# A change to a kernel

A Trainium2 kernel in raw Bass. Each change is traced through the code before it is run; then its result is given, and at the end why.

## The inputs

From the reference program:

~~~python
D_MODEL = 1024
BATCH = 1
SEQ = 256
DEPTH = 1
D_MIX = D_MODEL
ATT_HEADS = 8
HEAD_DIM = 64
D_ATT = ATT_HEADS * HEAD_DIM
CONV_GROUPS = 8
D_CONV = D_MIX - D_ATT
CONV_WIDTH = 31
Q_BLOCK = 128
N_EXPERTS = 32
TOP_K = 4
D_FF = 1024
SWIGLU_LIMIT = 7.0
SWIGLU_ALPHA = 1.702
RMS_EPS = 1e-6
LN_EPS = 1e-5
MASK_VALUE = -1e30
D_IN = 3 * D_ATT + ATT_HEADS + 2 * D_CONV
kernel_name = "hybrid_fox_conformer_moe_layer"
_drawn_inputs = setup_inputs
def setup_inputs(seed: int = 0) -> dict:
    key = jax.random.key(seed)
    ks = jax.random.split(key, 20)
    f32 = jnp.float32
    nrm = lambda k, shape, s: jax.random.normal(k, shape, f32) * s
    return {
        "x": nrm(ks[0], (BATCH, SEQ, D_MODEL), 1.0),
        "norm_mix_g": 1.0 + nrm(ks[1], (D_MODEL,), 0.02),
        "w_in": nrm(ks[2], (D_MODEL, D_IN), D_MODEL ** -0.5),
        "b_f": jax.random.uniform(ks[3], (ATT_HEADS,), f32, 1.0, 5.0),
        "b_glu": nrm(ks[4], (2 * D_CONV,), 0.02),
        "w_dw": nrm(ks[5], (CONV_WIDTH, D_CONV), CONV_WIDTH ** -0.5),
        "b_dw": nrm(ks[6], (D_CONV,), 0.02),
        "ln_g": 1.0 + nrm(ks[7], (D_CONV,), 0.02),
        "ln_b": nrm(ks[8], (D_CONV,), 0.02),
        "w_out": nrm(ks[9], (D_MIX, D_MODEL), D_MIX ** -0.5),
        "norm_ffn_g": 1.0 + nrm(ks[10], (D_MODEL,), 0.02),
        "w_router": nrm(ks[11], (D_MODEL, N_EXPERTS), D_MODEL ** -0.5),
        "b_router": nrm(ks[12], (N_EXPERTS,), 0.01),
        "w_gu": nrm(ks[13], (N_EXPERTS, D_MODEL, 2 * D_FF), D_MODEL ** -0.5),
        "b_gu": nrm(ks[14], (N_EXPERTS, 2 * D_FF), 0.02),
        "w_down": nrm(ks[15], (N_EXPERTS, D_FF, D_MODEL), D_FF ** -0.5),
        "b_down": nrm(ks[16], (N_EXPERTS, D_MODEL), 0.02),
        "norm_final_g": 1.0 + nrm(ks[17], (D_MODEL,), 0.02),
    }
def setup_inputs(seed=0):
    import zlib
    import numpy as np
    out = dict(_drawn_inputs(seed))
    spreads = {}
    factors = {'b_gu': 5.555, 'b_down': 6.379, 'norm_final_g': 2.869}
    for name, (base, spread) in spreads.items():
        noise = np.random.default_rng([zlib.crc32(name.encode()), seed]).standard_normal(out[name].shape)
        drawn = base * np.exp(spread * noise) if base else spread * noise
        out[name] = __import__('jax').numpy.asarray(drawn.astype(out[name].dtype))
    for name, factor in factors.items():
        out[name] = (out[name] * factor).astype(out[name].dtype)
    return out
~~~

## The kernel

This version passes the check below. Parts that the changes do not touch are left out, as marked.

~~~python
from contextlib import ExitStack
import concourse.bass as bass
import numpy as np
from concourse import mybir
F32 = mybir.dt.float32
BF16 = mybir.dt.bfloat16
I32 = mybir.dt.int32
U32 = mybir.dt.uint32
ALU = mybir.AluOpType
ACT = mybir.ActivationFunctionType
AX = mybir.AxisListType
P = 128
TOP_K = 4
# ... lines 14 to 19 left out
SENTINEL = 3e38
# ... lines 21 to 23 left out
BLOCK = 512
CAP = 64
def hybrid_layer(nc, x, norm_mix_g, w_in, b_f, b_glu, w_dw, b_dw, ln_g, ln_b, w_out, norm_ffn_g,
                 w_router, b_router, w_gu, b_gu, w_down, b_down, norm_final_g, out):
    _, SEQ, D = x.shape
    HEADS = b_f.shape[0]
# ... lines 30 to 33 left out
    E = w_router.shape[1]
    D_FF = w_down.shape[1]
    TB = SEQ // P
    KB = D // P
    CB = D_CONV // P
    FB = D_FF // P
    HALF = D // 2
# ... lines 41 to 48 left out
    PIECE_SLOT = {"glu_a": 2, "glu_g": 3, "q": 4, "k": 5, "v": 6, "out_conv": 9, "out_att": 10}
# ... lines 50 to 98 left out
    GROUPS = [(0, [0, 1, 2, 3]), (0, [4, 5, 6, 7])] + [(1, [h, h + 1]) for h in range(0, HEADS, 2)]
    with ExitStack() as ctx:
        def sb(name, shape, dt):
            return ctx.enter_context(nc.sbuf_tensor(name, shape, dt))
        def sem(name):
            return ctx.enter_context(nc.semaphore(name))
# ... lines 105 to 107 left out
        def blocks(first, n=1):
            return main[:, first * BLOCK:(first + n) * BLOCK]
# ... lines 110 to 113 left out
        hn = [blocks(6, 2), blocks(10, 2)]
        h_t = [blocks(at, 2).rearrange("p (k t) -> p k t", k=KB) for at in (8, 0)]
# ... lines 116 to 122 left out
        tok_t = blocks(0).rearrange("p (k c) -> p k c", k=KB)
# ... lines 124 to 137 left out
        wf_sb = unit(16)[:, 7 * SEQ:8 * SEQ].rearrange("p (k h) -> p k h", k=KB)
        count_i = unit(16)[:, 6 * SEQ:7 * SEQ].bitcast(I32)
        v_sb = blocks(0, 2).rearrange("p (s n) -> p s n", s=TB)
# ... lines 141 to 143 left out
        channel_sum = ln_s[:, 1, :]
        conv_y = blocks(10, 2).rearrange("p (c t) -> p c t", c=CB)
        att_y = blocks(12, 2).rearrange("p (c t) -> p c t", c=CB)
# ... lines 147 to 152 stand in the diff
        lent = sb("lent", [P, 2, BLOCK], F32)
        bgu_rows = sb("bgu_rows", [P, HALF], F32)
        bgu_wide = spare[:, :]
        assert 4 * E == P
        extra_sel = lent[:, 0, 0:4 * CAP].rearrange("p (u h c) -> p u h c", u=2, h=2)
        gates_t = extra_sel[0:E, :, :, :].rearrange("p u h c -> p (u h c)")
        ident = sb("ident", [P, P], F32)
        ident_b = lent[:, 1, 4 * CAP + P // 2:4 * CAP + P].bitcast(BF16)
        causal = lent[:, 1, 4 * CAP:4 * CAP + P // 2].bitcast(BF16)
        upto = sb("upto", [P, P], BF16)
        ones_b = sb("ones_b", [P, P], BF16)
        mean_w = unit(15)[:, 5 * SEQ - P:5 * SEQ]
        count = sb("count", [P, SEQ], F32)
# ... lines 166 to 172 stand in the diff
        stat = sb("stat", [P, 16], F32)
        amax = lent[:, 1, 456:480].rearrange("p (g n) -> p g n", n=4)
        asum = lent[:, 1, 480:504].rearrange("p (g n) -> p g n", n=4)
        assert len(GROUPS) == 6 and HEADS == 8 and TB * (E + 8 - TOP_K) == 72
        logits = sb("logits", [P, TB, E + 8 - TOP_K], F32)
        others = lent[:, 1, 384:384 + TB * (E + 8 - TOP_K)].rearrange("p (t e) -> p t e", t=TB)
# ... lines 179 to 189 stand in the diff
        weighted = lent[:, 1, 0:4 * CAP].rearrange("p (t c) -> p t c", t=TB)
        resid = ctx.enter_context(nc.psum_tensor("resid", [P, TB, D], F32))
        work = ctx.enter_context(nc.psum_tensor("work", [P, 4, 512], F32))
        GATE_BANK, UP_BANK, TURN_BANK, OUT_BANK = range(4)
        S_BANKS, T_BANK, O_BANK = (2, 3, 1, 2, 1, 2), 3, 0
        def act_bank(n):
            return TURN_BANK if isinstance(n, int) and n < E - 1 else GATE_BANK
        x_in = [sem(f"x_in{t}") for t in range(TB)]
        vecs_in, dw_in, wf_in, bf_in = sem("vecs_in"), sem("dw_in"), sem("wf_in"), sem("bf_in")
        bgu_in, router_in, final_gain_in = sem("bgu_in"), sem("router_in"), sem("final_gain_in")
        bdown_in, decay_in, result_out = sem("bdown_in"), sem("decay_in"), sem("result_out")
        glu_in = [{name: sem(f"{name}_in{half}") for name in PIECES[:2]} for half in range(2)]
        piece_in = {name: sem(f"{name}_in") for name in PIECES[2:]}
        load_full = [sem(f"load_full{s}") for s in range(LOAD_SEMS)]
        units_used, spare_in = sem("units_used"), sem("spare_in")
        up_spare_in, down_spare_in = sem("up_spare_in"), sem("down_spare_in")
        BDOWN_EXPERT = 4
        ident_step, ident_ready, consts_step, consts_ready = sem("ident_step"), sem("ident_ready"), sem("consts_step"), sem("consts_ready")
        count_step, count_ready, aug_zeroed = sem("count_step"), sem("count_ready"), sem("aug_zeroed")
        pads_ready = sem("pads_ready")
        x_squared, x_mean, x_root, x_scale, xn_ready = sem("x_squared"), sem("x_mean"), sem("x_root"), sem("x_scale"), sem("xn_ready")
        vecs_turned, cols_ready, xn_turned, xnt_ready, x_added = sem("vecs_turned"), sem("cols_ready"), sem("xn_turned"), sem("xnt_ready"), sem("x_added")
        xnt_acted, resid_opened = sem("xnt_acted"), sem("resid_opened")
        wf_zeroed, f_sum_ready, f_done, f_copied, taps_turned = sem("wf_zeroed"), sem("f_sum_ready"), sem("f_done"), sem("f_copied"), sem("taps_turned")
        proj_done, proj_copied, u_ready = sem("proj_done"), sem("proj_copied"), sem("u_ready")
        taps_started, tap_done, fg_step, decay_exp, decay_ready = sem("taps_started"), sem("tap_done"), sem("fg_step"), sem("decay_exp"), sem("decay_ready")
        mean_done, centred, squared, squares_summed, var_done, var_ready, root_ready = sem("mean_done"), sem("centred"), sem("squared"), sem("squares_summed"), sem("var_done"), sem("var_ready"), sem("root_ready")
        ln_step, normed, swish_sig, conv_ready = sem("ln_step"), sem("normed"), sem("swish_sig"), sem("conv_ready")
        scores_done, max_step, max_ready, exp_done, sum_step, probs_ready = sem("scores_done"), sem("max_step"), sem("max_ready"), sem("exp_done"), sem("sum_step"), sem("probs_ready")
        probs_turned, probs_t_ready, att_done, att_copied = sem("probs_turned"), sem("probs_t_ready"), sem("att_done"), sem("att_copied")
# ... lines 220 to 229 stand in the diff
        gate_clamped, up_clamped, sig_ready, glu_ready, act_ready = sem("gate_clamped"), sem("up_clamped"), sem("sig_ready"), sem("glu_ready"), sem("act_ready")
        act_turned, act_t_ready, y_ready, scattered = sem("act_turned"), sem("act_t_ready"), sem("y_ready"), sem("scattered")
        y_last, extra_sel_ready, bgu_ready = sem("y_last"), sem("extra_sel_ready"), sem("bgu_ready")
        o_squared, o_mean, o_root, o_scale, result_ready = sem("o_squared"), sem("o_mean"), sem("o_root"), sem("o_scale"), sem("result_ready")
        o_gained, last_ready = sem("o_gained"), sem("last_ready")
        last_half_ready = sem("last_half_ready")
        FIRST = 2
        OPS = TAPS - FIRST + 2
        BANK_OF = {n: (n - 1) % 4 for n in range(1, 10)} | {10: 1, 11: 0}
# ... lines 239 to 245 stand in the diff
            return ring[:, s * SLOT:(s + 1) * SLOT]
        def slot_of_piece(name):
            return chunk(PIECE_SLOT[name])
# ... lines 249 to 263 left out
        def _(sp):
            for t in range(TB):
                sp.dma_start(x_sb[:, t, :], x[0, t * P:(t + 1) * P, :]).then_inc(x_in[t], 16)
            at = 0
            for vec, n in ((norm_mix_g, KB), (b_glu, 2 * CB), (b_dw, CB), (ln_g, CB), (ln_b, CB)):
                sp.dma_start(vec_rows[at:at + n, :], vec.rearrange("(a p) -> a p", p=P)).then_inc(vecs_in, 16)
                at += n
            sp.dma_start(gain_rows, norm_ffn_g.rearrange("(m q) -> m q", q=4 * P)).then_inc(vecs_in, 16)
            sp.dma_start(dw_rows, w_dw).then_inc(dw_in, 16)
            for half in range(2):
                for name in PIECES[:2]:
                    c = PIECE_COLS[name] + 256 * half
                    src = w_in[:, c:c + 256].rearrange("(k p) n -> p k n", p=P)
                    sp.dma_start(piece(name)[:, :, 256 * half:256 * half + 256], src).then_inc(glu_in[half][name], 16)
            for name in PIECES[2:]:
                if name.startswith("out"):
                    first = D_ATT if name == "out_conv" else 0
                    src = w_out[first:first + HALF, :].rearrange("(k p) n -> p k n", p=P)
# ... lines 282 to 284 left out
                sp.dma_start(piece(name), src).then_inc(piece_in[name], 16)
                if name == "q":
                    for h in range(2):
                        sp.dma_start(bgu_wide[2 * E * h:2 * E * (h + 1), :], b_gu.rearrange("e (r n) -> (e r) n", n=D_FF)).then_inc(bgu_in, 16)
            released_slots = {ROWS_SLOT: ((vecs_turned, 1), (taps_turned, 1)),
                        PIECE_SLOT["glu_a"]: ((proj_done, 5),), PIECE_SLOT["glu_g"]: ((proj_done, 5),), PIECE_SLOT["q"]: ((proj_done, 7),),
# ... lines 291 to 297 stand in the diff
                return weight_rows(e, u, size)
            def weight_rows(e, u, size):
                if u < UP_UNITS:
# ... lines 301 to 304 left out
            def ring_rows(first, size, rows):
                return ring[:, unit_at(first) * UNIT:(unit_at(first) + size) * UNIT].rearrange("p (b n) -> p b n", b=rows)
            def load(k):
                for first, size in pieces(k):
                    from_ = rows_of(first, size)
                    sp.dma_start(ring_rows(first, size, from_.shape[1]), from_).then_inc(load_full[k % LOAD_SEMS], 16)
            def load_spare_row(b):
                sp.dma_start(spare_rows[b], rows_of(ROW_SPARE, 1)[:, b, :]).then_inc(spare_in, 16)
            def load_up_spare():
                sp.wait_ge(part_pool, 1)
                sp.wait_ge(logits_done, 1)
                for bank in range(2):
# ... lines 317 to 323 stand in the diff
            for k, (first, size) in enumerate(LOADS):
                if first >= UNITS * E:
# ... lines 326 to 328 left out
                if first >= LAP_END:
                    sp.wait_ge(units_used, used_for(first + size - 1))
                elif first in released:
                    for used in released[first]:
                        sp.wait_ge(*used)
                load(k)
                if first == FIRST_LAP[2 * CONV_SLOT]:
                    sp.wait_ge(bgu_ready, 2)
# ... lines 337 to 341 left out
            sp.wait_ge(units_used, used_for(GAIN_PLACE))
            sp.dma_start(final_gain, norm_final_g.partition_broadcast(P)).then_inc(final_gain_in, 16)
            def extra(e, r, o):
                sp.wait_ge(units_used, o * UNITS + UNITS * E)
                for k, (first, size) in enumerate(LOADS):
                    if first >= UNITS * E:
                        from_ = weight_rows(e, first - UNITS * E, size)
                        sp.dma_start(ring_rows(first, size, from_.shape[1]), from_).then_inc(load_full[k % LOAD_SEMS], 16)
            extras(sp, extra, experts_over(sp))
            for n in range(HALVES):
                t, half = n // 2, slice(n % 2 * HALF, (n % 2 + 1) * HALF)
# ... lines 353 to 359 left out
        def _(pool):
# ... lines 361 to 382 left out
            nc.gpsimd.memset(place[:, :, E:E + 1], 0.0).then_inc(count_ready, 1)
            nc.gpsimd.memset(logits[:, :, E:E + 8 - TOP_K], SENTINEL).then_inc(sentinels_ready, 1)
# ... lines 385 to 394 left out
            pool.wait_ge(aug_zeroed, 3)
            nc.gpsimd.memset(q_aug[96:P, :, :], 0.0).then_inc(aug_zeroed, 1)
# ... lines 397 to 402 stand in the diff
                pool.wait_ge(o_gained, h + 1)
                nc.gpsimd.tensor_scalar(result[:, 0, half], result[:, 0, half], stat[:, 10:11], None, ALU.mult).then_inc(result_ready, 1)
        @block.scalar
        def _(act):
            act.wait_ge(wf_zeroed, 1)
            act.dma_start(wf_sb[:, :, 0:HEADS], w_in[:, F_COL:F_COL + HEADS].rearrange("(k p) n -> p k n", p=P)).then_inc(wf_in, 16)
            act.dma_start(bf_col[:, :], b_f.rearrange("(a b) -> a b", b=1)).then_inc(bf_in, 16)
            def mean_square(src, junk, into, done):
                nc.scalar.activation(junk, src, ACT.Square, accum_out=into).then_inc(done, 1)
            act.wait_ge(ident_ready, 1)
            nc.scalar.activation(stat[:, 15:16], ident[:, 0:1], ACT.Sqrt)
            for t in range(TB):
# ... lines 415 to 417 left out
                nc.scalar.activation(stat[:, 4 + t:5 + t], stat[:, 2 + t:3 + t], ACT.Sqrt).then_inc(x_root, 1)
            act.wait_ge(vecs_turned, 1)
            nc.scalar.activation(cols[:, :], work[:, 3, 0:36], ACT.Copy).then_inc(cols_ready, 1)
# ... lines 421 to 427 left out
            for t in range(TB):
                nc.scalar.activation(resid[:, t, :], x_sb[:, t, :], ACT.Copy).then_inc(x_added, 1)
            act.dma_start(wr_sb[:, :, :].rearrange("p (m b) n -> p m (b n)", b=4), w_router.rearrange("(m p b) n -> p m (b n)", p=P, b=4)).then_inc(router_in, 16)
# ... lines 431 to 472 left out
            for h in range(2):
                rows = slice(2 * E * h, 2 * E * (h + 1))
# ... lines 475 to 491 left out
            def copy_output(qb):
                act.wait_ge(att_done, 2 if qb == 0 else len(GROUPS))
                nc.scalar.activation(att_y[:, :, qb * P:(qb + 1) * P], work[:, O_BANK, :].rearrange("p (k t) -> p k t", k=4),
                                     ACT.Copy).then_inc(att_copied, 1)
# ... lines 496 to 502 left out
            for c in range(CB):
                act.wait_ge(normed, c + 1)
                nc.scalar.activation(ln_tmp[:, c, :], conv_y[:, c, :], ACT.Sigmoid,
                                     bias=cols[:, LN_B + c:LN_B + c + 1]).then_inc(swish_sig, 1)
            copy_values(11)
            exps(2)
            exps(3)
            copy_output(0)
# ... lines 511 to 528 stand in the diff
            act.wait_ge(conv_ready, CB)
            mean_square(hn[0], squares_junk[0], stat[:, 8:9], h_squared)
# ... lines 531 to 544 stand in the diff
                act.wait_ge(gates_turned, 1)
                nc.scalar.activation(gates_t, work[0:E, TURN_BANK, 0:SEQ], ACT.Copy).then_inc(gates_t_ready, 1)
            def load_bdown():
# ... lines 548 to 552 left out
            def copy_act(n):
                act.wait_ge(act_turned, n + 1)
                to = last_act_flat if isinstance(n, int) and n == E - 1 else act_t_flat
                nc.scalar.activation(to, work[:, act_bank(n), :], ACT.Copy).then_inc(act_t_ready, 1)
            def copy_scatter(pair, buffer, rows, scattered_before):
# ... lines 558 to 560 left out
                nc.scalar.activation(scatter_sb[buffer][0:rows, :], work[0:rows, TURN_BANK, 0:TB * P], ACT.Copy).then_inc(scatter_ready, 1)
# ... lines 562 to 597 left out
            for t in range(TB):
                for h in range(2):
                    act.wait_ge(scattered, total * (HALVES * (SEQ // CAP - 1)) + (HALVES * (PAIRS - 1) + 2 * t + h + 1))
# ... lines 601 to 603 left out
                nc.scalar.activation(stat[:, 8 + t:9 + t], stat[:, 6 + t:7 + t], ACT.Sqrt).then_inc(o_root, 1)
# ... lines 605 to 610 left out
        def _(dve):
            V = nc.vector
            def inv_rms(n, src, mid, into, squared_sem, mean_sem, root_sem, scale_sem, roots_before=0):
                dve.wait_ge(squared_sem, n + 1)
                V.tensor_scalar(mid[0], src, 1.0 / D, RMS_EPS, ALU.mult, ALU.add).then_inc(mean_sem, 1)
# ... lines 616 to 618 left out
            def inv_rms_of_halves(n, squared_before, first, second, partial, mid, into, squared_sem, mean_sem, root_sem, scale_sem,
                                  roots_before=0):
                dve.wait_ge(squared_sem, squared_before + 1)
                V.tensor_scalar(partial, first, 1.0 / D, RMS_EPS, ALU.mult, ALU.add).then_inc(mean_sem, 1)
                dve.wait_ge(mean_sem, squared_before + 1)
                dve.wait_ge(squared_sem, squared_before + 2)
                V.tensor_scalar(mid[0], second, 1.0 / D, partial, ALU.mult, ALU.add).then_inc(mean_sem, 1)
                dve.wait_ge(root_sem, n + 1 + roots_before)
# ... lines 627 to 633 stand in the diff
                V.tensor_scalar(xn[:, t, :], x_sb[:, t, :], stat[:, 6 + t:7 + t], None, ALU.mult).then_inc(xn_ready, 1)
            dve.wait_ge(cols_ready, 1)
            for n in (0, 2, 3):
                t, g = n // 2, n % 2
                dve.wait_ge(xn_turned, n + 1)
                V.tensor_tensor(xn_t[:, 4 * g:4 * g + 4, t * P:(t + 1) * P], work[:, n, :].rearrange("p (k t) -> p k t", k=4),
                                cols[:, G_MIX + 4 * g:G_MIX + 4 * g + 4].unsqueeze(2).to_broadcast([P, 4, P]),
                                ALU.mult).then_inc(xnt_ready, 1)
            dve.wait_ge(proj_copied, 1)
            V.scalar_tensor_tensor(fg[:, 1, :], fg[:, 0, :], -1.0, fg[:, 0, :], ALU.mult, ALU.min).then_inc(fg_step, 1)
            dve.wait_ge(decay_exp, 1)
            V.tensor_scalar(fg[:, 3, :], fg[:, 2, :], 1.0, None, ALU.add).then_inc(fg_step, 1)
            dve.wait_ge(decay_exp, 2)
            V.scalar_tensor_tensor(fg[:, 5, :], fg[:, 0, :], 0.0, fg[:, 4, :], ALU.min, ALU.subtract).then_inc(fg_step, 1)
            V.memset(fg[:, 1, :], 1.0).then_inc(fg_step, 1)
            dve.wait_ge(fg_step, 4)
            V.tensor_tensor_scan(fg[:, 4, :], fg[:, 1, :], fg[:, 5, :], 0.0, ALU.mult, ALU.add).then_inc(fg_step, 1)
            dve.wait_ge(fg_step, 5)
            V.tensor_scalar(fg[:, 2, :], fg[:, 4, :], 1.0 / SCALE, None, ALU.mult).then_inc(decay_ready, 1)
            V.tensor_scalar(fg[:, 3, :], fg[:, 4, :], -1.0 / SCALE, None, ALU.mult).then_inc(decay_ready, 1)
# ... lines 654 to 709 left out
            V.tensor_tensor(channel_sum, ln_tmp[:, 0, :], ln_tmp[:, 1, :], ALU.add).then_inc(squares_summed, 1)
            normalise(1)
            dve.wait_ge(var_done, 1)
            V.tensor_scalar(ln_s[:, 0, :], work[:, LN_BANK, SEQ:2 * SEQ], LN_EPS, None, ALU.add).then_inc(var_ready, 1)
# ... lines 714 to 716 left out
            for c in range(CB):
                V.scalar_tensor_tensor(conv_y[:, c, :], conv_y[:, c, :], cols[:, LN_G + c:LN_G + c + 1], ln_s[:, 0, :],
                                       ALU.mult, ALU.mult).then_inc(normed, 1)
            copy_turned(0)
            for c in range(CB):
                dve.wait_ge(swish_sig, c + 1)
                V.scalar_tensor_tensor(conv_y[:, c, :], conv_y[:, c, :], cols[:, LN_B + c:LN_B + c + 1], ln_tmp[:, c, :],
                                       ALU.add, ALU.mult).then_inc(conv_ready, 1)
            row_max(2)
            copy_turned(1)
            for g in range(3, len(GROUPS) + 2):
                if g < len(GROUPS):
                    row_max(g)
                if g <= len(GROUPS):
# ... lines 731 to 733 left out
            steps = [0]
            def then(ins):
                steps[0] += 1
                ins.then_inc(top_step, 1)
                dve.wait_ge(top_step, steps[0])
            dve.wait_ge(router_in, 32)
            def copy_h_turned(t, g):
                dve.wait_ge(h_turned, 2 * t + g + 1)
                V.tensor_tensor(h_t[t][:, 4 * g:4 * g + 4, :], work[:, HT_BANKS[t][g], :].rearrange("p (k t) -> p k t", k=4),
                                cols[:, G_FFN + 4 * g:G_FFN + 4 * g + 4].unsqueeze(2).to_broadcast([P, 4, P]),
                                ALU.mult).then_inc(ht_ready, 1)
            def less_first_part(t, cut, casts):
                dve.wait_ge(part_act, casts)
                V.scalar_tensor_tensor(hn[t][:, cut], hn[t][:, cut], stat[:, 14 + t:15 + t], hn_parts[t][0][:, cut],
                                       ALU.mult, ALU.subtract).then_inc(part_dve, 1)
            def third_part(t, cut, casts):
# ... lines 750 to 777 stand in the diff
                return view.rearrange("p (m b j) -> p m b j", j=P, b=4)
            dve.wait_ge(h_done, 1)
            V.tensor_copy(interleaved(hn[0]), neighbours(resid[:, 0, :])).then_inc(h_copied, 1)
            copy_h_turned(0, 0)
# ... lines 782 to 804 stand in the diff
                dve.wait_ge(gathered, g)
                for t in range(TB):
                    done = V.tensor_scalar(select[:, t, :], count[:, bass.ds(r * CAP, CAP)], place[:, t, bass.ds(e, 1)], None,
                                           ALU.is_equal)
                done.then_inc(select_ready, 1)
            def weigh_tokens(e, r, parity, turned_before):
                if turned_before is not None:
                    dve.wait_ge(weighted_turned, turned_before)
                for t in range(TB):
                    done = V.tensor_scalar(weighted[:, t, parity * CAP:(parity + 1) * CAP], count[:, bass.ds(r * CAP, CAP)],
                                           place[:, t, bass.ds(e, 1)], gates[:, t, bass.ds(e, 1)], ALU.is_equal, ALU.mult)
                done.then_inc(weighted_ready, 1)
            def expert_pass(n, used):
# ... lines 818 to 822 left out
                V.tensor_tensor(sig_h, sig_h, gate_h, ALU.mult).then_inc(glu_ready, 1)
                dve.wait_ge(glu_ready, n + 1)
# ... lines 825 to 840 stand in the diff
                .then_inc(gates_ready, 1)
            dve.wait_ge(gates_ready, 1)
            then(V.tensor_scalar(over_f[0], work[0:1, TURN_BANK, TB * E:TB * E + E], float(CAP), None, ALU.is_gt))
            then(V.memset(over_f[3], 1.0))
            then(V.tensor_tensor_scan(over_f[1], over_f[3], over_f[0], 0.0, ALU.mult, ALU.add))
            then(V.tensor_tensor(over_f[2], over_f[1], over_f[0], ALU.subtract))
            then(V.tensor_copy(over[:, 0, :], over_f[0]))
            then(V.tensor_copy(over[:, 1, :], over_f[2]))
            V.tensor_copy(over_all[:, :], over_f[1][:, E - 1:E]).then_inc(over_ready, 1)
# ... lines 850 to 875 left out
            def gained(t, h):
                half = slice(h * HALF, (h + 1) * HALF)
# ... lines 878 to 894 left out
        def _(pe):
            def mm(out_, lhsT, rhs, start, stop):
                return nc.tensor.matmul(out_, lhsT, rhs, start=start, stop=stop, skip_group_check=True)
# ... lines 898 to 1006 left out
            def project(name, t, h, blocks=range(4)):
                for kb in blocks:
                    last = mm(resid[:, t, h * HALF:(h + 1) * HALF],
                              (conv_y if name == "out_conv" else att_y)[:, kb, t * P:(t + 1) * P],
                              piece(name)[:, kb, h * HALF:(h + 1) * HALF], False, False)
                return last
# ... lines 1013 to 1045 left out
            def fill_in(count_):
                for _ in range(count_):
# ... lines 1048 to 1051 left out
                    if (name, t, h) == ("out_att", 0, 1):
                        last.then_inc(h_done, 1)
                    if (name, t, h) == ("out_conv", 1, 1):
                        last.then_inc(conv_added, 1)
# ... lines 1056 to 1069 left out
            weigh_values(5)
            def turn_h(t, g):
                if t == 0:
# ... lines 1073 to 1106 stand in the diff
                        row = 2 * E * h + 2 * e + bank
                        mm(work[CAP * h:CAP * (h + 1), bank, :], ident[:, row:row + 1].to_broadcast([P, CAP]), bgu_rows[:, :], True, False)
            pe.wait_ge(bgu_ready, 2)
            bias(0, (GATE_BANK,))
            pe.wait_ge(chosen_ready, 1)
            for t in range(TB):
                for s in range(t + 1):
                    mm(work[:, TURN_BANK, t * E:(t + 1) * E], (upto if s == t else ones_b)[:, :], chosen_b[:, s, :], s == 0, s == t)
# ... lines 1115 to 1149 left out
                    pe.wait_ge(load_full[k % LOAD_SEMS], landed(k) if o is None else o * 16 + landed(k))
            def extra_bias(e, o):
                pe.wait_ge(extra_sel_ready, o + 1)
# ... lines 1153 to 1160 stand in the diff
                        for h in range(2):
                            columns_ = up_spare[bank] if n == UP_SPARE else unit(unit_at(n))[:, bank * D_FF:(bank + 1) * D_FF]
                            w = columns_.rearrange("p (j h b) -> p h j b", h=2, b=4)[:, h, :, :]
                            to = work[CAP * h:CAP * (h + 1), bank, :].rearrange("p (j b) -> p j b", b=4)
                            last = mm(to, tok_t[:, kb, :], w, False, kb == KB - 1)
# ... lines 1166 to 1192 left out
            def expert(e):
# ... lines 1194 to 1207 left out
                    pe.wait_ge(scatter_ready, pair)
                    scatter(before, parity, 0)
                turn_act(e)
# ... lines 1211 to 1217 stand in the diff
                    turn_weights()
                if e == BDOWN_EXPERT - 1:
                    pe.wait_ge(scatter_ready, pair + 1)
                    turn_gates()
            def last_expert(e):
# ... lines 1223 to 1228 left out
                turn_weights()
                scatter(before, 1, 1)
                down(e - 1, e - 1, between=lambda: turn_act(e))
# ... lines 1232 to 1242 stand in the diff
                last.then_inc(gathered, 1)
            gather_first()
            for e in range(E - 1):
# ... lines 1246 to 1283 left out
~~~

## The check

Each version is built for the chip and then run in the instruction-level simulator with its race detector on. The run must end, and the outputs must be finite and agree with the reference within bounds. A version can fail by a data race, a semaphore race, a deadlock, NaN or inf, wrong values, a read of memory that it has not written, or a refusal by the build. The simulator fills memory that was never written with NaN and refuses most reads of bytes that still belong to an earlier tile.

## Change 1, to the kernel above

~~~diff
--- before.py
+++ after.py
@@ -147,6 +147,7 @@
         conv_odd = blocks(12, 2).rearrange("p (c t) -> p c t", c=CB)
         early_probs = blocks(12, 2).rearrange("p (b n) -> p b n", b=2)
         hn_parts = [[blocks(n).bitcast(BF16) for n in at] for at in ((14, 15, 2), (3, 4, 5))]
+        scaled_half = blocks(5)
         squares_junk = [blocks(14, 2), blocks(3, 2)]
         y_sb = [[blocks(9), blocks(10)], [blocks(12), blocks(13)]]
         final_gain = unit(unit_at(GAIN_PLACE))[:, 0:D]
@@ -166,7 +167,10 @@
         cols = sb("cols", [P, 36], F32)
         dw_cols = unit(16)[:, 6 * SEQ:6 * SEQ + CB * TAPS].rearrange("p (c j) -> p c j", c=CB)
         G_MIX, B_A, B_G, B_DW, LN_G, LN_B, G_FFN = 0, 8, 12, 16, 20, 24, 28
-        f_sum = lent[:, 1, 504:504 + HEADS]
+        tile_sum = lent[:, 0, 0:E]
+        f_sum = tile_sum[:, 0:HEADS]
+        route_parts = lent[:, 1, 0:TB * P].rearrange("p (t n) -> p t n", t=TB)
+        assert 4 * E == P
         bf_col = sb("bf_col", [HEADS, 1], F32)
         wr_sb = lent[:, 0, 4 * CAP:4 * CAP + KB * E].rearrange("p (k e) -> p k e", k=KB)
         br_row = sb("br_row", [P, E], F32)
@@ -179,11 +183,11 @@
         top8 = sb("top8", [P, TB, 8], F32)
         weights = sb("weights", [P, TB, E], F32)
         top_s = sb("top_s", [P, 2, TB], F32)
-        chosen = sb("chosen", [P, TB, E], F32)
+        over_rows = sb("over_rows", [1, TB, E], F32)
         chosen_b = sb("chosen_b", [P, TB, E], BF16)
         gates = sb("gates", [P, TB, E], F32)
         place = sb("place", [P, TB, E + 1], F32)
-        over_f = [kept[0:1, t, :] for kept in (weights, chosen) for t in range(TB)]
+        over_f = [kept[0:1, t, :] for kept in (weights, over_rows) for t in range(TB)]
         over = sb("over", [1, 2, E], I32)
         over_all = sb("over_all", [1, 1], I32)
         select = sb("select", [P, TB, CAP], BF16)
@@ -220,10 +224,10 @@
         conv_added, h_done, h_copied, h_squared, h_mean, h_root, h_scale = sem("conv_added"), sem("h_done"), sem("h_copied"), sem("h_squared"), sem("h_mean"), sem("h_root"), sem("h_scale")
         h1_copied, h_turned, ht_ready = sem("h1_copied"), sem("h_turned"), sem("ht_ready")
         part_act, part_dve, part_pool, part_last = sem("part_act"), sem("part_dve"), sem("part_pool"), sem("part_last")
-        logits_done = sem("logits_done")
+        logits_done, route_done, route_copied, part_rest = sem("logits_done"), sem("route_done"), sem("route_copied"), sem("part_rest")
         top_step, top_diff, top_exp, gates_ready = sem("top_step"), sem("top_diff"), sem("top_exp"), sem("gates_ready")
         sentinels_ready, choice_step = sem("sentinels_ready"), sem("choice_step")
-        choice_ready, chosen_ready = sem("choice_ready"), sem("chosen_ready")
+        chosen_ready = sem("chosen_ready")
         places_done, gates_turned, gates_t_ready, place_ready, over_ready = sem("places_done"), sem("gates_turned"), sem("gates_t_ready"), sem("place_ready"), sem("over_ready")
         select_ready, gathered, tok_t_ready = sem("select_ready"), sem("gathered"), sem("tok_t_ready")
         weighted_ready, weighted_turned, scatter_ready = sem("weighted_ready"), sem("weighted_turned"), sem("scatter_ready")
@@ -239,7 +243,9 @@
         LN_BANK = 2
         HALVES = 2 * TB
         HT_BANKS = ((1, 2), (0, 1))
-        LOGITS_BANKS = (3, 2)
+        LOGITS_BANKS, SUM_AT = (3, 2), 256
+        TOP_AT = 8 - TOP_K
+        H1_CUTS = [slice(0, HALF), slice(HALF, HALF + 2 * P), slice(HALF + 2 * P, D)]
         def piece(name):
             return slot_of_piece(name).rearrange("p (k n) -> p k n", k=4 if name.startswith("out") else KB)
         def chunk(s):
@@ -291,7 +297,7 @@
                         PIECE_SLOT["k"]: ((proj_done, 9),), PIECE_SLOT["v"]: ((proj_done, 11),),
                         CONV_SLOT: ((proj_done, 11), (conv_ready, CB)),
                         KEYS_SLOT: ((tap_done, CB * OPS), (decay_in, 32), (scores_done, len(GROUPS))),
-                        PIECE_SLOT["out_conv"]: ((conv_added, 1),), PIECE_SLOT["out_att"]: ((h_done, 3),)}
+                        PIECE_SLOT["out_conv"]: ((conv_added, 1),), PIECE_SLOT["out_att"]: ((h_done, 4),)}
             released = {FIRST_LAP[2 * slot]: used for slot, used in released_slots.items()}
             def rows_of(first, size):
                 e, u = SEQUENCE[first]
@@ -317,7 +323,7 @@
                     sp.dma_start(up_spare[bank], rows_of(UP_SPARE, 1)[:, 0, bank * D_FF:(bank + 1) * D_FF]).then_inc(up_spare_in, 16)
             def load_down_spare():
                 row = rows_of(DOWN_SPARE, 1)
-                sp.wait_ge(choice_ready, 1)
+                sp.wait_ge(chosen_ready, 1)
                 sp.dma_start(lent[:, :, :].rearrange("p h n -> p (h n)"), row[:, 1, :]).then_inc(down_spare_in, 16)
                 sp.wait_ge(part_last, 2)
                 sp.dma_start(blocks(10, 2), row[:, 0, :]).then_inc(down_spare_in, 16)
@@ -397,6 +403,13 @@
             pool.wait_ge(aug_zeroed, 4)
             pool.wait_ge(part_act, 2)
             nc.gpsimd.tensor_tensor(hn_parts[0][2], hn[0], hn_parts[0][1], ALU.subtract).then_inc(part_pool, 1)
+            second = slice(HALF, D)
+            pool.wait_ge(h_scale, 2)
+            pool.wait_ge(probs_t_ready, len(GROUPS))
+            nc.gpsimd.tensor_scalar(scaled_half, hn[1][:, second], stat[:, 15:16], None, ALU.mult).then_inc(part_rest, 1)
+            pool.wait_ge(part_rest, 1)
+            pool.wait_ge(part_act, 4)
+            nc.gpsimd.tensor_tensor(hn[1][:, second], scaled_half, hn_parts[1][0][:, second], ALU.subtract).then_inc(part_rest, 1)
             pool.wait_ge(o_scale, 1)
             for h in range(2):
                 half = slice(h * HALF, (h + 1) * HALF)
@@ -511,18 +524,20 @@
             for g in range(4, len(GROUPS)):
                 exps(g)
             def root_h(t):
-                act.wait_ge(h_mean, 1 if t == 0 else 3)
+                act.wait_ge(h_mean, 1 if t == 0 else 4)
                 nc.scalar.activation(stat[:, 12 + t:13 + t], stat[:, 10 + t:11 + t], ACT.Sqrt).then_inc(h_root, 1)
-            def square_h1(half):
-                act.wait_ge(h1_copied, half + 1)
-                cut = slice(half * HALF, (half + 1) * HALF)
-                mean_square(hn[1][:, cut], squares_junk[1][:, cut], (stat[:, 9:10], stat[:, 0:1])[half],
-                            h_squared)
+            def square_h1(n):
+                act.wait_ge(h1_copied, n + 1)
+                cut = H1_CUTS[n]
+                mean_square(hn[1][:, cut], squares_junk[1][:, cut], (stat[:, 9:10], stat[:, 0:1], stat[:, 2:3])[n], h_squared)
+            def copy_route(t):
+                act.wait_ge(route_done, t + 1)
+                nc.scalar.activation(route_parts[:, t, :], work[:, LOGITS_BANKS[t], 0:P], ACT.Copy).then_inc(route_copied, 1)
             def cast_first_part(t, cut):
                 act.wait_ge(h_scale, t + 1)
                 nc.scalar.activation(hn_parts[t][0][:, cut], hn[t][:, cut], ACT.Copy, scale=stat[:, 14 + t:15 + t]).then_inc(part_act, 1)
-            def cast_second_part(t, cut, rests):
-                act.wait_ge(part_dve, rests)
+            def cast_second_part(t, cut, rest, rests):
+                act.wait_ge(rest, rests)
                 nc.scalar.activation(hn_parts[t][1][:, cut], hn[t][:, cut], ACT.Copy).then_inc(part_act, 1)
             whole, halves = slice(0, D), (slice(0, HALF), slice(HALF, D))
             act.wait_ge(h_copied, 1)
@@ -531,14 +546,15 @@
             copy_output(1)
             root_h(0)
             cast_first_part(0, whole)
-            cast_second_part(0, whole, 1)
-            square_h1(0)
-            square_h1(1)
+            cast_second_part(0, whole, part_dve, 1)
+            for n in range(3):
+                square_h1(n)
             root_h(1)
+            copy_route(0)
             cast_first_part(1, halves[0])
             cast_first_part(1, halves[1])
-            cast_second_part(1, halves[0], 2)
-            cast_second_part(1, halves[1], 3)
+            cast_second_part(1, halves[0], part_dve, 2)
+            cast_second_part(1, halves[1], part_rest, 2)
             act.wait_ge(top_diff, 1)
             nc.scalar.activation(weights[:, :, :], weights[:, :, :], ACT.Exp).then_inc(top_exp, 1)
             def copy_gates():
@@ -627,7 +643,7 @@
                 V.reciprocal(into, mid[1]).then_inc(scale_sem, 1)
                 dve.wait_ge(scale_sem, n + 1)
             dve.wait_ge(ident_ready, 1)
-            V.tensor_reduce(f_sum[:, :], ident[:, :].rearrange("p (i h) -> p h i", i=4)[:, 0:HEADS, :], AX.X, ALU.add).then_inc(f_sum_ready, 1)
+            V.tensor_reduce(tile_sum, ident[:, :].rearrange("p (i h) -> p h i", i=4), AX.X, ALU.add).then_inc(f_sum_ready, 1)
             for t in range(TB):
                 inv_rms(t, stat[:, t:t + 1], (stat[:, 2 + t:3 + t], stat[:, 4 + t:5 + t]), stat[:, 6 + t:7 + t],
                         x_squared, x_mean, x_root, x_scale)
@@ -750,28 +766,29 @@
                 dve.wait_ge(part_act, casts)
                 V.tensor_tensor(hn_parts[t][2][:, cut], hn[t][:, cut], hn_parts[t][1][:, cut], ALU.subtract).then_inc(part_last, 1)
             whole, halves = slice(0, D), (slice(0, HALF), slice(HALF, D))
+            def scale_logits(t):
+                dve.wait_ge(logits_done, t + 1)
+                V.scalar_tensor_tensor(logits[:, t, 0:E], work[:, LOGITS_BANKS[t], SUM_AT:SUM_AT + E], stat[:, 14 + t:15 + t], br_row[:, :],
+                                       ALU.mult, ALU.add).then_inc(choice_step, 1)
+            def find_largest(t, scaled):
+                dve.wait_ge(choice_step, scaled)
+                V.max(out=top8[:, t, :], in_=logits[:, t, :]).then_inc(choice_step, 1)
+            def strike_largest(t, found):
+                dve.wait_ge(choice_step, found)
+                V.match_replace(out=others[:, t, :], in_to_replace=top8[:, t, :], in_values=logits[:, t, :], imm_value=-SENTINEL)\
+                    .then_inc(choice_step, 1)
             def choose():
-                for t in range(TB):
-                    dve.wait_ge(logits_done, t + 1)
-                    V.scalar_tensor_tensor(logits[:, t, 0:E], work[:, LOGITS_BANKS[t], 0:E], stat[:, 14 + t:15 + t], br_row[:, :],
-                                           ALU.mult, ALU.add).then_inc(choice_step, 1)
-                for t in range(TB):
-                    dve.wait_ge(choice_step, t + 1)
-                    V.max(out=top8[:, t, :], in_=logits[:, t, 0:E]).then_inc(choice_step, 1)
-                dve.wait_ge(choice_step, 2 * TB)
-                V.memset(top8[:, :, TOP_K:8], SENTINEL).then_inc(choice_step, 1)
-                dve.wait_ge(choice_step, 2 * TB + 1)
                 dve.wait_ge(sentinels_ready, 1)
-                for t in range(TB):
-                    V.match_replace(out=others[:, t, :], in_to_replace=top8[:, t, :], in_values=logits[:, t, :], imm_value=-SENTINEL)\
-                        .then_inc(choice_step, 1)
-                dve.wait_ge(choice_step, 3 * TB + 1)
+                scale_logits(0)
+                find_largest(0, 1)
+                scale_logits(1)
+                strike_largest(0, 2)
+                find_largest(1, 3)
+                strike_largest(1, 5)
+                dve.wait_ge(choice_step, 6)
                 V.tensor_tensor(chosen_b[:, :, :], others[:, :, 0:E], logits[:, :, 0:E], ALU.not_equal).then_inc(chosen_ready, 1)
-                less_first_part(1, halves[1], 4)
-                V.tensor_tensor(chosen[:, :, :], others[:, :, 0:E], logits[:, :, 0:E], ALU.not_equal).then_inc(choice_ready, 1)
-                V.tensor_tensor(weights[:, :, :], logits[:, :, 0:E], top8[:, :, 0:1].to_broadcast([P, TB, E]), ALU.subtract)\
-                    .then_inc(top_diff, 1)
-                dve.wait_ge(choice_ready, 1)
+                less_first_part(1, halves[0], 3)
+                dve.wait_ge(chosen_ready, 1)
             def neighbours(view):
                 return view.rearrange("p (m j b) -> p m b j", j=P, b=4)
             def interleaved(view):
@@ -782,23 +799,32 @@
             copy_h_turned(0, 1)
             inv_rms(0, stat[:, 8:9], (stat[:, 10:11], stat[:, 12:13]), stat[:, 14:15], h_squared, h_mean, h_root, h_scale)
             less_first_part(0, whole, 1)
-            for half in (slice(0, HALF), slice(HALF, D)):
-                dve.wait_ge(h_done, 2 + half.start // HALF)
-                V.tensor_copy(interleaved(hn[1][:, half]), neighbours(resid[:, 1, half])).then_inc(h1_copied, 1)
-            copy_h_turned(1, 0)
+            dve.wait_ge(h_done, 2)
+            V.tensor_copy(interleaved(hn[1][:, halves[0]]), neighbours(resid[:, 1, halves[0]])).then_inc(h1_copied, 1)
+            def copy_quarter(q):
+                dve.wait_ge(h_done, 3 + q)
+                V.tensor_copy(hn[1][:, H1_CUTS[1 + q]].rearrange("p (b j) -> p b j", j=P),
+                              resid[:, 1, HALF:D].rearrange("p (j b) -> p b j", b=4)[:, 2 * q:2 * q + 2, :]).then_inc(h1_copied, 1)
+            copy_quarter(0)
             dve.wait_ge(h_squared, 2)
             V.tensor_scalar(stat[:, 1:2], stat[:, 9:10], 1.0 / D, RMS_EPS, ALU.mult, ALU.add).then_inc(h_mean, 1)
             dve.wait_ge(h_mean, 2)
             dve.wait_ge(h_squared, 3)
-            V.tensor_scalar(stat[:, 11:12], stat[:, 0:1], 1.0 / D, stat[:, 1:2], ALU.mult, ALU.add).then_inc(h_mean, 1)
+            V.tensor_scalar(stat[:, 3:4], stat[:, 0:1], 1.0 / D, stat[:, 1:2], ALU.mult, ALU.add).then_inc(h_mean, 1)
+            copy_quarter(1)
+            copy_h_turned(1, 0)
+            dve.wait_ge(h_mean, 3)
+            dve.wait_ge(h_squared, 4)
+            V.tensor_scalar(stat[:, 11:12], stat[:, 2:3], 1.0 / D, stat[:, 3:4], ALU.mult, ALU.add).then_inc(h_mean, 1)
             copy_h_turned(1, 1)
             dve.wait_ge(h_root, 2)
             V.reciprocal(stat[:, 15:16], stat[:, 13:14]).then_inc(h_scale, 1)
+            dve.wait_ge(route_done, 2)
+            V.tensor_copy(route_parts[:, 1, :], work[:, LOGITS_BANKS[1], 0:P]).then_inc(route_copied, 1)
             dve.wait_ge(h_scale, 2)
-            less_first_part(1, halves[0], 3)
             choose()
             dve.wait_ge(places_done, 1)
-            V.tensor_tensor(place[:, :, 0:E], work[:, TURN_BANK, 0:TB * E].rearrange("p (t e) -> p t e", t=TB), chosen[:, :, :],
+            V.tensor_tensor(place[:, :, 0:E], work[:, TURN_BANK, 0:TB * E].rearrange("p (t e) -> p t e", t=TB), chosen_b[:, :, :],
                             ALU.mult).then_inc(place_ready, 1)
             dve.wait_ge(place_ready, 1)
             def select_tokens(e, r, g):
@@ -825,16 +851,21 @@
                 dve.wait_ge(up_clamped, n + 1)
                 V.scalar_tensor_tensor(gate_h.rearrange("p (b j) -> p j b", b=4), up_h.rearrange("p (j b) -> p j b", b=4), 1.0,
                                        sig_h.rearrange("p (j b) -> p j b", b=4), ALU.add, ALU.mult).then_inc(act_ready, 1)
-            def copy_tokens(g):
+            def copy_tokens(g, rows=slice(0, KB)):
                 dve.wait_ge(gathered, g + 1)
-                V.tensor_tensor(tok_t, work[:, OUT_BANK, :].rearrange("p (k c) -> p k c", k=KB),
-                                cols[:, G_FFN:G_FFN + KB].unsqueeze(2).to_broadcast([P, KB, CAP]), ALU.mult).then_inc(tok_t_ready, 1)
+                V.tensor_tensor(tok_t[:, rows, :], work[:, OUT_BANK, :].rearrange("p (k c) -> p k c", k=KB)[:, rows, :],
+                                cols[:, G_FFN + rows.start:G_FFN + rows.stop].unsqueeze(2).to_broadcast([P, rows.stop - rows.start, CAP]),
+                                ALU.mult).then_inc(tok_t_ready, 1)
             select_tokens(0, 0, 0)
+            dve.wait_ge(part_rest, 2)
             third_part(1, halves[0], 5)
             third_part(1, halves[1], 6)
-            copy_tokens(0)
+            V.tensor_tensor(weights[:, :, :], logits[:, :, 0:E], top8[:, :, TOP_AT:TOP_AT + 1].to_broadcast([P, TB, E]), ALU.subtract)\
+                .then_inc(top_diff, 1)
+            copy_tokens(0, slice(0, KB // 2))
+            copy_tokens(0, slice(KB // 2, KB))
             dve.wait_ge(top_exp, 1)
-            then(V.tensor_tensor(weights[:, :, :], weights[:, :, :], chosen[:, :, :], ALU.mult))
+            then(V.tensor_tensor(weights[:, :, :], weights[:, :, :], chosen_b[:, :, :], ALU.mult))
             then(V.reduce_sum(top_s[:, 0, :], weights[:, :, :], AX.X))
             then(V.reciprocal(top_s[:, 1, :], top_s[:, 0, :]))
             V.tensor_tensor(gates[:, :, :], weights[:, :, :], top_s[:, 1, :].unsqueeze(2).to_broadcast([P, TB, E]), ALU.mult)\
@@ -1073,34 +1104,45 @@
                     pe.wait_ge(h_copied, 1)
                     pe.wait_ge(exp_done, len(GROUPS))
                 else:
-                    pe.wait_ge(h1_copied, g + 1)
-                    if g > 0:
-                        pe.wait_ge(ht_ready, 1)
+                    pe.wait_ge(h1_copied, 1)
+                    pe.wait_ge(ht_ready, 2)
                 for j in range(4):
+                    if (t, g) == (1, 1) and j % 2 == 0:
+                        pe.wait_ge(h1_copied, 2 + j // 2)
                     last = nc.tensor.transpose(work[:, HT_BANKS[t][g], j * P:(j + 1) * P], hn[t][:, (4 * g + j) * P:(4 * g + j + 1) * P],
                                                ident[:, :])
                 last.then_inc(h_turned, 1)
             def route(t, blocks):
                 for kb in blocks:
-                    last = mm(work[:, LOGITS_BANKS[t], 0:E], h_t[t][:, kb, :], wr_sb[:, kb, :], kb == 0, kb == KB - 1)
+                    i = kb % 4
+                    last = mm(work[E * i:E * (i + 1), LOGITS_BANKS[t], 0:P], wr_sb[:, kb, :], h_t[t][:, kb, :], kb < 4, kb >= 4)
                 return last
+            def add_routes(t):
+                pe.wait_ge(route_copied, t + 1)
+                mm(work[:, LOGITS_BANKS[t], SUM_AT:SUM_AT + E], route_parts[:, t, :], tile_sum, True, True).then_inc(logits_done, 1)
+            def project_quarter(q):
+                for kb in range(4):
+                    last = mm(resid[:, 1, HALF:D].rearrange("p (j b) -> p j b", b=4)[:, :, 2 * q:2 * q + 2], att_y[:, kb, P:2 * P],
+                              piece("out_att")[:, kb, HALF:D].rearrange("p (j b) -> p j b", b=4)[:, :, 2 * q:2 * q + 2], False, False)
+                last.then_inc(h_done, 1)
             turn_h(0, 0)
             turn_h(0, 1)
             fill_in(1)
             pe.wait_ge(att_copied, 2)
             project("out_att", 1, 0).then_inc(h_done, 1)
-            project("out_att", 1, 1).then_inc(h_done, 1)
+            project_quarter(0)
+            project_quarter(1)
             turn_h(1, 0)
+            turn_h(1, 1)
             pe.wait_ge(router_in, 32)
-            pe.wait_ge(ht_ready, 2)
             pe.wait_ge(probs_t_ready, len(GROUPS))
-            route(0, range(0, KB // 2))
-            turn_h(1, 1)
-            route(0, range(KB // 2, KB)).then_inc(logits_done, 1)
+            route(0, range(0, KB)).then_inc(route_done, 1)
             pe.wait_ge(ht_ready, 3)
             route(1, range(0, KB // 2))
             pe.wait_ge(ht_ready, 4)
-            route(1, range(KB // 2, KB)).then_inc(logits_done, 1)
+            route(1, range(KB // 2, KB)).then_inc(route_done, 1)
+            add_routes(0)
+            add_routes(1)
             def bias(e, banks=(GATE_BANK, UP_BANK)):
                 for bank in banks:
                     for h in range(2):
@@ -1153,8 +1195,11 @@
                 for bank in (GATE_BANK, UP_BANK):
                     mm(work[:, bank, :], extra_sel[:, bank, :, :].rearrange("p h c -> p (h c)"), bgu_rows[:, :], True, False)
             def up(g, e, o=None):
-                pe.wait_ge(tok_t_ready, g + 1)
+                if not (isinstance(g, int) and g == 0):
+                    pe.wait_ge(tok_t_ready, g + 2)
                 for kb in range(KB):
+                    if isinstance(g, int) and g == 0 and kb % (KB // 2) == 0:
+                        pe.wait_ge(tok_t_ready, 1 + kb // (KB // 2))
                     n = PLACE[e, kb]
                     arrived_unit(n, o)
                     for bank in (GATE_BANK, UP_BANK):
@@ -1211,7 +1256,7 @@
                 if e > 1:
                     scatter(before, parity, 1)
                 if e < E - 2:
-                    pe.wait_ge(tok_t_ready, e + 2)
+                    pe.wait_ge(tok_t_ready, e + 3)
                     down(e, e)
                 if parity == 1:
                     pe.wait_ge(weighted_ready, e + 1)
@@ -1232,11 +1277,11 @@
                 down(e, e)
             def gather_first():
                 pe.wait_ge(select_ready, 1)
-                pe.wait_ge(part_pool, 1)
-                pe.wait_ge(part_act, 6)
                 for n in range(3 * TB):
-                    if n == 3 * TB - 1:
-                        pe.wait_ge(part_last, 2)
+                    if n == 2:
+                        pe.wait_ge(part_pool, 1)
+                    if n >= 3:
+                        pe.wait_ge(*((part_act, 4), (part_act, 6), (part_last, 2))[n - 3])
                     for kb in range(KB):
                         last = mm(work[:, OUT_BANK, kb * CAP:(kb + 1) * CAP], hn_parts[n // 3][n % 3][:, kb * P:(kb + 1) * P],
                                   select[:, n // 3, :], n == 0 and kb == 0, n == 3 * TB - 1)
~~~

### Trace

1. The hunks, in diff order.
- `scaled_half = blocks(5)`: a new F32 name on block 5, which `hn_parts[1][2]` also covers.
- `f_sum` becomes part of `tile_sum = lent[:, 0, 0:E]`; `route_parts` is `lent[:, 1, 0:256]`.
- `chosen` goes; `over_rows` is one partition. `chosen_b` takes over its reads.
- New semaphores: `route_done`, `route_copied`, `part_rest`. `choice_ready` is removed.
- `SUM_AT = 256`, `TOP_AT = 4`, `H1_CUTS` of 512, 256 and 256 columns.
- SP: `out_att` slot waits for `h_done` 4; the down spare waits for `chosen_ready`.
- Pool: scales and subtracts the second half of `hn[1]`.
- ACT: three squares, `copy_route`, changed rest semaphores, `root_h(1)` waits for `h_mean` 4.
- DVE: `tile_sum` reduce, new `choose`, `copy_quarter`, `route_parts[:, 1]` copy, split `copy_tokens`, later `top_diff`.
- PE: `route` by 32-partition groups, `add_routes`, `project_quarter`, and shifted waits in `up`, `expert` and `gather_first`.

2. Block 5 and the Pool chain. Pool writes `scaled_half` after `h_scale` 2, and increments `part_rest` to 1. It then waits for `part_act` 4 and overwrites `hn[1][:, 512:1024]`, taking `part_rest` to 2.
Could PE still be transposing that half? `h_scale` 2 follows `copy_h_turned(1, 1)` on DVE, which waits for `h_turned` 4, so the transposes are over. ACT's casts 3 and 4 are the other readers, and `part_act` 4 covers them. DVE's third part writes block 5 behind `dve.wait_ge(part_rest, 2)`. Closed on the printed lines.

3. `part_act` counts: tile 0 gives 1 and 2, tile 1's first casts 3 and 4, second casts 5 and 6. `part_dve` reaches 2 by `less_first_part(1, halves[0], 3)`, and ACT waits for 2. The second half waits for `part_rest` 2. In `gather_first`, n = 2 needs `part_pool`, and n = 3, 4, 5 need `part_act` 4, `part_act` 6 and `part_last` 2. These agree with the producers.

4. The choice. `logits` has 36 columns, four of them `SENTINEL`, so `V.max` returns four sentinels and then the four largest logits. `TOP_AT = 4` is therefore the largest real one.
`choice_step` runs: scale 0 is 1, max 0 is 2, scale 1 is 3, strike 0 is 4, max 1 is 5, strike 1 is 6. The waits 1, 2, 3, 5 and 6 each follow their producer. `not_equal` into BF16 yields 0 and 1 exactly, so the products with `chosen_b` keep their values. Closed.

5. Lent memory. `tile_sum` occupies columns 0 to 32 of row 0 and `wr_sb` starts at 256, so they are apart. In row 1 `route_parts` ends at 256, where `causal` starts, and `others` starts at 384. The SP load over `lent` waits for `chosen_ready` 1, behind the last read of `others` and, through `logits_done`, behind `tile_sum` and `route_parts`. Unprinted users of these columns cannot be judged here.

6. The routing arithmetic. For kb = 0 and 4, i = 0: output partitions 0 to 31, start then stop. kb = 3 and 7 use 96 to 127. Each group has its own quadrant, so a start clears only its own bits, as the Trainium skill's PSUM page states. `add_routes` sums the four groups with `tile_sum`, giving [128 tokens, 32]. Its start clears bits, not data, and the parts were meant to be copied by then. Values are right if the copies are ordered.

7. Are they? `route_copied` has two incrementers: ACT in `copy_route(0)`, and DVE in `V.tensor_copy(route_parts[:, 1, :], ...)`. PE waits with `pe.wait_ge(route_copied, t + 1)`, so for t = 0 the value 1 is enough.
ACT's copy waits for `route_done` 1, DVE's for `route_done` 2. Does anything put ACT's before DVE's? DVE waits for `h_root` 2, which ACT posts in `root_h(1)`, before `copy_route(0)` in its queue. That orders only the root. DVE's copy can land while ACT's is still pending, and PE would then read `route_parts[:, 0, :]` too early. The wait for 1 can be met by either engine: a semaphore race stands.

8. `project_quarter` and `copy_quarter`. `resid` is [128, 2, 1024] F32, 8 KiB a partition. `resid[:, 1, HALF:D]` is 512 F32, which is 2 KiB, exactly one bank.
PE, in program order: `project("out_att", 1, 0)` posts `h_done` 2; quarter 0 posts 3; quarter 1 follows at once with four matmuls and posts 4. DVE's `copy_quarter(0)` waits for `h_done` 3 and reads columns 512 + 4j + {0, 1}. Quarter 1 writes columns 512 + 4j + {2, 3}, on all 128 partitions.

9. Does a line hold quarter 1 until that copy ends? Between `project_quarter(0)` and `project_quarter(1)` there is no wait, and the function has none. `h1_copied` is waited for only in `turn_h(1, ...)`, after both quarters. So `copy_quarter(0)` and quarter 1's matmuls are unordered.
The elements are disjoint, but the bank and all four quadrants are the same. The Trainium skill's PSUM page says a TensorE write and a VectorE read on one bank and quadrant collide even at disjoint columns, and asks for guarding by bank. Before the change, the two halves of tile 1 lay in different banks, so the copy of half 0 never met the writes of half 1. This collision is new.

10. `copy_quarter(1)` waits for `h_done` 4, after which PE has no further printed write to that bank. Only the first quarter is exposed. The overlap is likely in time: DVE's wait is released just as PE begins four more matmuls on the bank, unless DVE is still busy with `hn[1]`'s first half. Being unordered does not depend on that timing.

11. Remaining places. `h_squared` counts 1 for tile 0 and 2, 3, 4 for the cuts; `h_mean` counts 1, 2, 3, 4, matching `root_h(1)`. `stat[:, 2:3]` and `stat[:, 3:4]` are reused well after the first norm. `tok_t_ready` gains one increment from the split first copy, and `g + 2`, `e + 3` follow it. `turn_h(1, 1)` into bank 1 waits for `ht_ready` 2. No cycle shows: Pool, ACT and DVE wait in the order of their producers.

12. Weighing. Two faults remain: the unguarded bank shared by quarter 1's writes and `copy_quarter(0)`'s read, and the `route_copied` wait that either ACT or DVE can satisfy. The bank conflict is met earlier in the program and needs no unusual schedule, since nothing at all orders the pair. The semaphore race follows at the router. The forecast is a data race of the PSUM bank kind, with a semaphore race as the next candidate should the detector accept disjoint columns in one bank.

Verdict before the run: it fails with a data race (chance of passing: 9 in 100).

### Result

The version failed with a data race.

~~~text
PsumBankConflict: PSUM bank conflict (core 0): DVE READ(resid) and the earlier PE WRITE(resid) both use PSUM bank 3, partitions 0-31, and nothing orders them: the earlier instruction is PE instruction #322 and engine DVE is only synchronized with PE instructions through #318.
Prior Instruction I-2595 :  PE Matmult out=[dt.float32@resid_set+1538:[[2048, 128], [4, 128], [1, 2]]] in=[dt.float32@ring_set+44546:[[45056, 128], [4, 128], [1, 2]], dt.float32@main_set+7040:[[8192, 128], [1, 128]]] start_tensor_calc=False stop_tensor_calc=False tile_size=(128, 128) tile_position=(0, 0)  update:S[h_done]++1
Current Instruction I-1452 : DVE TensorCopy wait:S[h_done]>=3 out=[dt.float32@main_set+5632:[[8192, 128], [1, 256]]] in=[dt.float32@resid_set+1536:[[2048, 128], [1, 2], [4, 128]]]  update:S[h1_copied]++1
~~~

## Trying a fix

Step 9 found it: PE #322, at `resid` offset 1538, is `project_quarter(1)`'s last matmul; the DVE TensorCopy at 1536 is `copy_quarter(0)`, ordered only through #318. PE must wait for `h1_copied` 2 between the quarters. Step 7's `route_copied` wait must count both copies.

~~~diff
--- before.py
+++ after.py
@@ -1119,5 +1119,5 @@
                 return last
             def add_routes(t):
-                pe.wait_ge(route_copied, t + 1)
+                pe.wait_ge(route_copied, TB)
                 mm(work[:, LOGITS_BANKS[t], SUM_AT:SUM_AT + E], route_parts[:, t, :], tile_sum, True, True).then_inc(logits_done, 1)
             def project_quarter(q):
@@ -1132,4 +1132,5 @@
             project("out_att", 1, 0).then_inc(h_done, 1)
             project_quarter(0)
+            pe.wait_ge(h1_copied, 2)
             project_quarter(1)
             turn_h(1, 0)
~~~

`h1_copied` reaches 2 only after `copy_quarter(0)`, which needs `h_done` 3 from quarter 0, so the new wait makes no cycle. Both `route_copied` increments need at most `route_done` 2, posted before `add_routes(0)`, and a wait for 2 leaves none uncounted. The counts otherwise stay. The remaining risk is a fault hidden behind this early stop, likely an unprinted user of the `lent` columns or block 5. Chance of passing: 77 in 100.

The patched version passed the check.

The run confirms that the patched version passes; it was not run on a chip. `pe.wait_ge(h1_copied, 2)` cures the bank conflict by real order, and gives up the overlap of `copy_quarter(0)` with quarter 1's matmuls. `pe.wait_ge(route_copied, TB)` makes `add_routes(0)` wait for DVE's copy too, so that overlap goes as well. No run tested either wait alone.

## Why change 1 failed

The rule that decides comes from the skill page on PSUM: engines are kept apart by bank × quadrant, not by address. Before the change, PE could write half 1 while DVE copied half 0, and those halves lie in two different banks; that protected the lines without a wait.

On a chip, accesses overlapping in time raise `PSUM_COLLISION` and the read mostly returns wrong data, so harm is real though timing-dependent (not run).

The trace in hindsight. Steps 8 and 9 decided it, naming the exact pair. Step 9 says "`h1_copied` is waited for only in `turn_h(1, ...)`"; ACT's `square_h1` also waits for it. PE has no other printed wait for it, so the finding holds. Step 2 says "ACT's casts 3 and 4 are the other readers"; `square_h1` reads that half too, earlier in ACT's queue, and cast 3 (`halves[0]`) reads only the first half.

Step 12's doubt about disjoint columns is settled: the detector rejects them. Step 7's shared `route_copied` was not reached by the failing run. The printed code supports it: DVE's increment is ordered neither after PE's wait for 1 nor after ACT's increment. In the patched version PE's wait counts both, so none is left uncounted. Step 5 left unprinted users of the lent columns open; the patched version's run reported no fault there.

To carry over. When two engines use one PSUM bank, as when a projection is split so that another engine copies the first piece early, check that their accesses are ordered or lie in different quadrants, because disjoint columns of one bank and quadrant still conflict.
